# A change to a kernel

A Trainium2 kernel in Tile for eight cores. Each change is traced through the code before it is run; then its result is given, and at the end why.

## The reference

~~~python
import jax, jax.numpy as jnp
from jax import lax
import numpy as np
D_MODEL = 1024
BATCH = 1
SEQ = 1024
DEPTH = 1
MEM_LEN = 256
EXPAND = 2
D_MIX = EXPAND * D_MODEL
GLA_HEADS = 4
GLA_HEAD_K = 128
GLA_HEAD_V = 256
GLA_KEY_WIDTH = GLA_HEADS * GLA_HEAD_K
GLA_VAL_WIDTH = GLA_HEADS * GLA_HEAD_V
GLA_LOWRANK = 16
GLA_GATE_TAU = 16.0
HGRN_HEADS = 4
HGRN_HEAD_DIM = 128
HGRN_WIDTH = HGRN_HEADS * HGRN_HEAD_DIM
LB_FLOOR = 1e-30
XATTN_HEADS = 4
XATTN_HEAD_DIM = 128
XATTN_WIDTH = XATTN_HEADS * XATTN_HEAD_DIM
SPLIT_SIZES = (GLA_KEY_WIDTH, GLA_KEY_WIDTH, GLA_VAL_WIDTH, GLA_LOWRANK,
               HGRN_WIDTH, HGRN_WIDTH, HGRN_WIDTH,
               XATTN_WIDTH,
               D_MIX)
D_IN_PROJ = 6160
CHUNK = 16
NORM_EPS = 1e-6
kernel_name = "hybrid_gla_hgrn2_memxattn_parallel_heads"
def rms_norm(x, w):
    xf = x.astype(jnp.float32)
    y = xf * lax.rsqrt(jnp.mean(xf * xf, axis=-1, keepdims=True) + NORM_EPS)
    return (y * w.astype(jnp.float32)).astype(x.dtype)
def split_heads(t, n_heads):
    b, s, w = t.shape
    return t.reshape(b, s, n_heads, w // n_heads).transpose(0, 2, 1, 3)
def merge_heads(t):
    b, h, s, d = t.shape
    return t.transpose(0, 2, 1, 3).reshape(b, s, h * d)
def chunked_gated_linear_attention(q, k, v, log_g):
    b_, h_, s_, dk = q.shape
    dv = v.shape[-1]
    n = s_ // CHUNK
    qf = q.astype(jnp.float32).reshape(b_, h_, n, CHUNK, dk)
    kf = k.astype(jnp.float32).reshape(b_, h_, n, CHUNK, dk)
    vf = v.astype(jnp.float32).reshape(b_, h_, n, CHUNK, dv)
    bcum = jnp.cumsum(log_g.astype(jnp.float32).reshape(b_, h_, n, CHUNK, dk), axis=3)
    b_last = bcum[..., CHUNK - 1:CHUNK, :]
    causal = jnp.tril(jnp.ones((CHUNK, CHUNK), dtype=bool))[:, :, None]
    diff = bcum[..., :, None, :] - bcum[..., None, :, :]
    decay = jnp.where(causal, jnp.exp(jnp.where(causal, diff, 0.0)), 0.0)
    scores = jnp.einsum('bhnid,bhnjd,bhnijd->bhnij', qf, kf, decay)
    o_intra = jnp.einsum('bhnij,bhnjv->bhniv', scores, vf)
    chunk_kv = jnp.einsum('bhncd,bhncv->bhndv', kf * jnp.exp(b_last - bcum), vf)
    chunk_decay = jnp.exp(b_last[..., 0, :])
    def step(state, inp):
        dec, kv = inp
        return dec[..., None] * state + kv, state
    init = jnp.zeros((b_, h_, dk, dv), jnp.float32)
    _, states_prev = lax.scan(step, init, (jnp.moveaxis(chunk_decay, 2, 0), jnp.moveaxis(chunk_kv, 2, 0)))
    o_inter = jnp.einsum('bhncd,nbhdv->bhncv', qf * jnp.exp(bcum), states_prev)
    return (o_intra + o_inter).reshape(b_, h_, s_, dv)
def setup_float32(seed: int = 0) -> dict:
    key = jax.random.key(0)
    ks = jax.random.split(key, 14)
    f32 = jnp.float32
    nrm = lambda k, shape, scale: (jax.random.normal(k, shape, f32) * scale).astype(f32)
    return {
        "x": nrm(ks[0], (BATCH, SEQ, D_MODEL), 1.0),
        "mem": nrm(ks[1], (BATCH, MEM_LEN, D_MODEL), 1.0),
        "norm_w": 1.0 + nrm(ks[2], (DEPTH, D_MODEL), 0.1),
        "w_in": nrm(ks[3], (DEPTH, D_MODEL, D_IN_PROJ), D_MODEL ** -0.5),
        "gla_w_gate_up": nrm(ks[4], (DEPTH, GLA_LOWRANK, GLA_KEY_WIDTH), GLA_LOWRANK ** -0.5),
        "gla_b_gate": nrm(ks[5], (DEPTH, GLA_KEY_WIDTH), 0.1),
        "gla_norm_w": 1.0 + nrm(ks[6], (DEPTH, GLA_HEAD_V), 0.1),
        "hgrn_lower_bounds": nrm(ks[7], (DEPTH, HGRN_WIDTH), 0.5),
        "hgrn_norm_w": 1.0 + nrm(ks[8], (DEPTH, HGRN_HEAD_DIM), 0.1),
        "mem_norm_w": 1.0 + nrm(ks[9], (DEPTH, D_MODEL), 0.1),
        "w_mem_kv": nrm(ks[10], (DEPTH, D_MODEL, 2 * XATTN_WIDTH), D_MODEL ** -0.5),
        "xattn_norm_w": 1.0 + nrm(ks[11], (DEPTH, XATTN_HEAD_DIM), 0.1),
        "w_out": nrm(ks[12], (DEPTH, D_MIX, D_MODEL), D_MIX ** -0.5),
        "final_norm_w": 1.0 + nrm(ks[13], (D_MODEL,), 0.1),
    }
def reference_float32(x, mem, norm_w, w_in, gla_w_gate_up, gla_b_gate, gla_norm_w, hgrn_lower_bounds,
              hgrn_norm_w, mem_norm_w, w_mem_kv, xattn_norm_w, w_out, final_norm_w):
    dtype = x.dtype
    split_idx = [int(i) for i in np.cumsum(SPLIT_SIZES)[:-1]]
    lb_p = jax.nn.softmax(hgrn_lower_bounds.astype(jnp.float32), axis=0)
    lower_bounds = jnp.cumsum(lb_p, axis=0) - lb_p[0]
    for layer in range(DEPTH):
        h = rms_norm(x, norm_w[layer])
        proj = jnp.einsum('bsd,de->bse', h, w_in[layer])
        (gq, gk, gv, glr, hq, hf, hi, xq, gate) = jnp.split(proj, split_idx, axis=-1)
        glr_up = jnp.einsum('bsr,rk->bsk', glr, gla_w_gate_up[layer]) + gla_b_gate[layer]
        gla_log_a = jax.nn.log_sigmoid(glr_up.astype(jnp.float32)) / GLA_GATE_TAU
        gla_o = chunked_gated_linear_attention(
            split_heads(gq, GLA_HEADS) * (GLA_HEAD_K ** -0.5), split_heads(gk, GLA_HEADS),
            split_heads(gv, GLA_HEADS), split_heads(gla_log_a, GLA_HEADS))
        gla_o = merge_heads(rms_norm(gla_o, gla_norm_w[layer]))
        lb = lower_bounds[layer]
        zf = hf.astype(jnp.float32)
        hgrn_log_f = jnp.logaddexp(jnp.log(jnp.maximum(lb, LB_FLOOR)),
                                   jnp.log1p(-lb) + jax.nn.log_sigmoid(zf))
        hgrn_k = (1.0 - lb) * jax.nn.sigmoid(-zf)
        hgrn_o = chunked_gated_linear_attention(
            split_heads(hq, HGRN_HEADS), split_heads(hgrn_k, HGRN_HEADS),
            split_heads(hi, HGRN_HEADS), split_heads(hgrn_log_f, HGRN_HEADS))
        hgrn_o = merge_heads(rms_norm(hgrn_o, hgrn_norm_w[layer]))
        m = rms_norm(mem, mem_norm_w[layer])
        mkv = jnp.einsum('bmd,de->bme', m, w_mem_kv[layer])
        mk, mv = jnp.split(mkv, 2, axis=-1)
        s = jnp.einsum('bhsd,bhmd->bhsm', split_heads(xq, XATTN_HEADS).astype(jnp.float32),
                       split_heads(mk, XATTN_HEADS).astype(jnp.float32)) * (XATTN_HEAD_DIM ** -0.5)
        p = jax.nn.softmax(s, axis=-1)
        xo = jnp.einsum('bhsm,bhmd->bhsd', p, split_heads(mv, XATTN_HEADS).astype(jnp.float32))
        xo = merge_heads(rms_norm(xo, xattn_norm_w[layer]))
        mixed = jnp.concatenate([gla_o, hgrn_o, xo], axis=-1).astype(dtype)
        mixed = mixed * jax.nn.silu(gate)
        x = x + jnp.einsum('bse,ed->bsd', mixed, w_out[layer]).astype(dtype)
    return rms_norm(x, final_norm_w)
_drawn_inputs = setup_float32
def setup_float32(seed=0):
    import zlib
    import numpy as np
    out = dict(_drawn_inputs(seed))
    spreads = {}
    factors = {'gla_b_gate': 3.395}
    for name, (base, spread) in spreads.items():
        noise = np.random.default_rng([zlib.crc32(name.encode()), seed]).standard_normal(out[name].shape)
        drawn = base * np.exp(spread * noise) if base else spread * noise
        out[name] = __import__('jax').numpy.asarray(drawn.astype(out[name].dtype))
    for name, factor in factors.items():
        out[name] = (out[name] * factor).astype(out[name].dtype)
    return out
def setup_inputs():
    return {k: jnp.asarray(v).astype(jnp.bfloat16) for k, v in setup_float32(0).items()}
def reference(**inputs):
    out = reference_float32(**{k: v.astype(jnp.float32) for k, v in inputs.items()})
    return jax.tree.map(lambda v: v.astype(jnp.bfloat16), out)
~~~

## The kernel

This version passes the check below.

~~~python
import math
import concourse.bass as bass
from concourse import mybir
from concourse.kernels.custom_comms.operand import DstId, remote_transfer
from concourse.libnrt import PhysicalAddress, get_dma_mask_from_physical, logical_to_physical_core_id
BF = mybir.dt.bfloat16
F32 = mybir.dt.float32
AF = mybir.ActivationFunctionType
OP = mybir.AluOpType
EPS = 1e-6
LN_FLOOR = math.log(1e-30)
QSCALE = 128 ** -0.5
BIG = 1e30
SILU_MIN = -40.0
GROUPS = [list(range(8))]
S, D, NK = 1024, 1024, 8
C_GQ, C_GK, C_GV, C_LR, C_HQ, C_HF, C_HI, C_XQ, C_G = 0, 512, 1024, 2048, 2064, 2576, 3088, 3600, 4112
def input_shard_spec():
    return {}
class K:
    def __init__(self, tc, ins, outs):
        self.tc, self.nc, self.ins, self.outs = tc, tc.nc, ins, outs
    def consts(self, pool):
        nc = self.nc
        self.ident = pool.tile([128, 128], BF, name="ident")
        nc.gpsimd.memset(self.ident[:], 0.0)
        nc.gpsimd.affine_select(out=self.ident[:], in_=self.ident[:], pattern=[[-1, 128]], compare_op=OP.not_equal,
                                fill=1.0, base=0, channel_multiplier=1)
        self.eps = pool.tile([128, 1], F32, name="eps")
        nc.gpsimd.memset(self.eps[:], EPS)
        self.lnq = pool.tile([128, 1], F32, name="lnq")
        nc.gpsimd.memset(self.lnq[:], math.log(QSCALE))
        self.ones = pool.tile([128, 128], BF, name="ones")
        nc.gpsimd.memset(self.ones[:], 1.0)
        self.zeros = pool.tile([128, 512], F32, name="zeros")
        nc.gpsimd.memset(self.zeros[:], 0.0)
        self.mask = pool.tile([128, 128], mybir.dt.int16, name="mask")
        nc.gpsimd.memset(self.mask[:], 1)
        nc.gpsimd.affine_select(out=self.mask[:], in_=self.mask[:], pattern=[[1, 128]], compare_op=OP.is_ge,
                                fill=0.0, base=0, channel_multiplier=-1)
    def load_vectors(self, pool, psum, rows, into, at):
        nc = self.nc
        n = rows.shape[0]
        tp = psum.tile([128, 32], BF, name="tp")
        nc.tensor.transpose(tp[:, 0:n], rows[:], self.ident[0:n, 0:n])
        nc.vector.tensor_copy(into[:, at : at + n], tp[:, 0:n])
    def wslice(self, col, n):
        return self.ins["w_in"][0, :, bass.ds(col, n)].rearrange("(k p) c -> p k c", p=128)
    def load_w(self, pool, col, n, name, t=None):
        t = t or pool.tile([128, NK, n], BF, name=name)
        self.nc.sync.dma_start(out=t[:], in_=self.wslice(col, n))
        return t
    def norm_rows(self, x_sb, split, part=None):
        nc, scr = self.nc, self.sx
        junk = scr.tile([128, D], BF, name="junk")[:]
        rs = scr.tile([128, 1], F32, name="rs", bufs=8)[:]
        if split == 2:
            ss = scr.tile([128, 2], F32, name="ss")
            nc.scalar.activation(junk[:, 0:512], x_sb[:, 0:512], AF.Square, accum_out=ss[:, 0:1])
            nc.vector.scalar_tensor_tensor(junk[:, 512:D], x_sb[:, 512:D], 1.0, x_sb[:, 512:D], OP.mult, OP.mult,
                                           accum_out=ss[:, 1:2])
            nc.vector.tensor_tensor(rs, ss[:, 0:1], ss[:, 1:2], OP.add)
        elif split == 1:
            nc.vector.scalar_tensor_tensor(junk, x_sb, 1.0, x_sb, OP.mult, OP.mult, accum_out=rs)
        else:
            nc.scalar.activation(junk, x_sb, AF.Square, accum_out=rs)
        nc.scalar.activation(rs, rs, AF.Ln, bias=self.eps[:], scale=1.0 / D)
        nc.scalar.activation(rs, rs, AF.Exp, scale=-0.5)
        src = x_sb if part is None else part
        h = scr.tile([128, D], BF, name="h_sb", bufs=6)[:, 0 : src.shape[1]]
        nc.vector.tensor_scalar(h, src, rs, None, OP.mult)
        return h
    def transposed(self, psum, h, vec, dst, eng=None):
        nc = self.nc
        for j in range(2):
            tp = psum.tile([128, 4, 128], BF, name="tp")
            for k in range(4):
                nc.tensor.transpose(tp[:, k, :], h[:, (j * 4 + k) * 128 : (j * 4 + k + 1) * 128], self.ident[:])
            nc.vector.tensor_tensor(dst[:, j * 4 : j * 4 + 4, :], tp[:],
                                    vec[:, j * 4 : j * 4 + 4].unsqueeze(2).to_broadcast([128, 4, 128]), OP.mult)
    def x_tile(self, psum, i):
        self.transposed(psum, self.hs[i], self.vecn, self.hT0[:, :, i * 128 : (i + 1) * 128])
    def h_rhs(self, k, half):
        if half == 0:
            return self.hT0[:, k, :].rearrange("p (r s) -> p r s", r=4)
        return self.hT1[:, k // 4 * 4 : k // 4 * 4 + 4, k % 4, :]
    def h_lhsT(self, k, i):
        if i < 4:
            return self.hT0[:, k, i * 128 : (i + 1) * 128]
        return self.hT1[:, k // 4 * 4 + i - 4, k % 4, :]
    def proj(self, psum, w, half, name="pj"):
        nc = self.nc
        p = psum.tile([128, 512], F32, name=name)
        for k in range(NK):
            nc.tensor.matmul(p[:].rearrange("c (r s) -> c r s", r=4), lhsT=w[:, k, :], rhs=self.h_rhs(k, half),
                             start=k == 0, stop=k == NK - 1)
        return p
    def softplus_tail(self, scr, z):
        nc = self.nc
        a = scr.tile([128, 512], F32, name="sp_a")
        nc.scalar.activation(a[:], z, AF.Abs)
        nc.scalar.activation(a[:], a[:], AF.Exp, scale=-1.0)
        l = scr.tile([128, 512], F32, name="sp_l")
        nc.scalar.activation(l[:], a[:], AF.Ln, bias=1.0)
        return l
    def silu(self, one, scr, g, w, name):
        nc = self.nc
        gs = scr.tile([128, 512], BF, name="si_g")
        nc.vector.tensor_scalar(gs[:], g[:], SILU_MIN, None, OP.max)
        e = scr.tile([128, 512], F32, name="si_e")
        nc.scalar.activation(e[:], gs[:], AF.Exp, scale=-1.0)
        nc.scalar.activation(e[:], e[:], AF.Ln, bias=1.0)
        sg = scr.tile([128, 512], BF, name="si_s")
        nc.scalar.activation(sg[:], e[:], AF.Exp, scale=-1.0)
        out = one.tile([128, 512], BF, name=name)
        nc.vector.scalar_tensor_tensor(out[:], gs[:], w, sg[:], OP.mult, OP.mult)
        return out
    def head_sq(self, psum, scr, os, vector=False):
        nc = self.nc
        ssq = psum.tile([128, 512], F32, name="at")
        for b, o in enumerate(os):
            sq = scr.tile([128, 512], BF, name="ho_sq")
            if vector and b:
                nc.vector.tensor_copy(sq[:], o[:])
                nc.vector.tensor_tensor(sq[:], sq[:], sq[:], OP.mult)
            else:
                nc.scalar.activation(sq[:], o[:], AF.Square)
            nc.tensor.matmul(ssq[:], lhsT=self.ones[:], rhs=sq[:], start=b == 0, stop=b == len(os) - 1)
        return ssq
    def head_rs(self, scr, ssq, dv):
        rs = scr.tile([128, 512], F32, name="ho_rs")
        self.nc.scalar.activation(rs[:], ssq[:], AF.Ln, bias=self.eps[:], scale=1.0 / dv)
        self.nc.scalar.activation(rs[:], rs[:], AF.Exp, scale=-0.5)
        return rs
    def head_mul(self, scr, o, rs, sg, dst):
        nc = self.nc
        t = scr.tile([128, 512], BF, name="ho_t")
        nc.vector.tensor_tensor(t[:], o[:], rs[:], OP.mult)
        nc.vector.tensor_tensor(dst.rearrange("p (h n) b s -> p h n b s", h=2)[:, :, :, 0, :],
                                t[:].rearrange("p (n s) -> p n s", n=4).unsqueeze(1).to_broadcast([128, 2, 4, 128]),
                                sg[:].rearrange("p (n s) -> p n s", n=4).unsqueeze(1).to_broadcast([128, 2, 4, 128]), OP.mult)
    def head_out(self, psum, scr, os, sgs, dst, dv):
        rs = self.head_rs(scr, self.head_sq(psum, scr, os), dv)
        for b, (o, sg) in enumerate(zip(os, sgs)):
            self.head_mul(scr, o, rs, sg, dst[:, :, b : b + 1, :])
    def send_mix(self, sem, every, src):
        self.cc.remote_dma_broadcast_einops(every[:].rearrange("p r b s -> p r (b s)"), src.rearrange("p r b s -> p r (b s)"),
                                            remote_sem=self.cc.sems[sem], rearrange="R p S f -> S p R f")
    def arms(self):
        for arm in self.tc.SwitchCoreId([mybir.EngineType.Pool], n=128):
            lg = arm.logical
            rank = lg % 8
            node = arm.node_id_4 & 1 if hasattr(arm, "node_id_4") else 0
            phys = [logical_to_physical_core_id(lg - rank + r, node, trn_type="TRN2") for r in range(8)]
            yield rank, lambda to: PhysicalAddress.from_phys(phys[to]), lambda a, to: get_dma_mask_from_physical(phys[a], phys[to])
    def send(self, pa, mask, sem, src, dst):
        self.cc.remote_dma_fused([remote_transfer(dst_ids=[DstId(rid=pa.rid, pnc=pa.pnc)], dma_engine_mask=mask,
                                                  remote_sem=sem.sem, src=src, dst=dst)])
    def send_kv(self):
        for rank, pa, mask in self.arms():
            to = (rank + 4) % 8
            self.send(pa(to), mask(rank, to), self.cc.sems[5], self.kv[:], self.kvr[:])
    def wait_kv(self):
        for rank, pa, mask in self.arms():
            self.cc.wait_inc(self.cc.sems[5], bin(mask((rank + 4) % 8, rank)).count("1"), acquire=[self.kvr[:]])
    def x_queries(self, ppj, two, wxq, half):
        qp = self.proj(ppj, wxq, half)
        xq = two.tile([128, 512], BF, name="xq")
        self.nc.scalar.copy(xq[:], qp[:])
        return xq
    def x_scores(self, pat, two, xq, kv):
        nc = self.nc
        mx = two.tile([128, 4], F32, name="mx")
        sm = two.tile([128, 4], F32, name="sm")
        pr = two.tile([128, 4, 256], BF, name="pr", bufs=1)
        for m in range(2):
            sc = pat.tile([128, 2, 256], F32, name="at")
            for n in range(2):
                nn = m * 2 + n
                nc.tensor.matmul(sc[:, n, :], lhsT=xq[:, nn * 128 : nn * 128 + 128], rhs=kv[:, 0:256], start=True, stop=True)
            mm = mx[:, m * 2 : m * 2 + 2]
            nc.vector.tensor_reduce(mm, sc[:], mybir.AxisListType.X, OP.max)
            nc.vector.tensor_scalar(mm, mm, -QSCALE, None, OP.mult)
            for n in range(2):
                nn = m * 2 + n
                nc.scalar.activation(pr[:, nn, :], sc[:, n, :], AF.Exp, bias=mx[:, nn : nn + 1], scale=QSCALE,
                                     accum_out=sm[:, nn : nn + 1])
        nc.vector.reciprocal(sm[:], sm[:])
        for n in range(4):
            nc.vector.tensor_scalar(pr[:, n, :], pr[:, n, :], sm[:, n : n + 1], None, OP.mult)
        return pr
    def x_turn(self, ptp, two, pr):
        pT = two.tile([128, 2, 4, 128], BF, name="pT", bufs=1)
        for j in range(2):
            tp = ptp.tile([128, 4, 128], BF, name="tp")
            for n in range(4):
                self.nc.tensor.transpose(tp[:, n, :], pr[:, n, j * 128 : j * 128 + 128], self.ident[:])
            self.nc.scalar.copy(pT[:, j], tp[:])
        return pT
    def x_values(self, ppj, pT, kv):
        o = ppj.tile([128, 512], F32, name="pj")
        for j in range(2):
            self.nc.tensor.matmul(o[:], lhsT=kv[:, 256 + j * 128 : 384 + j * 128], rhs=pT[:, j].rearrange("p n s -> p (n s)"),
                                  start=j == 0, stop=j == 1)
        return o
def gla_role(kk, head):
    tc, nc, ins = kk.tc, kk.nc, kk.ins
    with tc.sbuf_pool(name="g1", bufs=1) as one, tc.sbuf_pool(name="g2", bufs=2) as two, \
            tc.psum_pool(name="gtp", bufs=2) as ptp, tc.psum_pool(name="gpj", bufs=4) as ppj, \
            tc.psum_pool(name="gat", bufs=2) as pat:
        wv = one.tile([128, NK, 272], BF, name="wv")
        nc.sync.dma_start(out=wv[:, :, 256:272], in_=kk.wslice(C_LR, 16))
        nc.sync.dma_start(out=wv[:, :, 0:256], in_=kk.wslice(C_GV + head * 256, 256))
        wup = one.tile([17, 128], BF, name="wup")
        nc.sync.dma_start(out=wup[0:16, :], in_=ins["gla_w_gate_up"][0, :, bass.ds(head * 128, 128)])
        nc.sync.dma_start(out=wup[16:17, :], in_=ins["gla_b_gate"][0:1, bass.ds(head * 128, 128)])
        wg = kk.load_w(one, C_G + head * 256, 256, "wg")
        wk = kk.load_w(one, C_GK + head * 128, 128, "wk", kk.wlate)
        wq = kk.load_w(one, C_GQ + head * 128, 128, "wq")
        wxq = kk.load_w(one, C_XQ + head * 128, 128, "wxq")
        wxg = kk.load_w(one, C_G + 1536 + head * 128, 128, "wxg")
        kk.load_wout()
        vsb = one.tile([128, 8, 256], BF, name="vsb")
        mine1 = [one.tile([128, 8, 1, 128], BF, name=f"mine1{b}") for b in range(2)]
        lrs = one.tile([128, 8, 16], BF, name="lrs")
        lrT = one.tile([17, S], BF, name="lrT")
        nc.gpsimd.memset(lrT[:], 1.0)
        pall = one.tile([128, 9], F32, name="pall")
        nc.vector.memset(pall[:], 0.0)
        cs, eqs, eks, gs, sgs, qts, kts, As, kTs = [], [], [], [], [[], []], [], [], [], []
        def v_stage(half):
            for i in range(half * 4, half * 4 + 4):
                if i < 3:
                    kk.x_tile(ptp, i + 1)
                pv = ppj.tile([128, 512], F32, name="pj")
                for k in range(NK):
                    nc.tensor.matmul(pv[:, 0:272], lhsT=kk.h_lhsT(k, i), rhs=wv[:, k, :], start=k == 0, stop=k == NK - 1)
                nc.vector.tensor_copy(lrs[:, i, :], pv[:, 256:272])
                nc.scalar.copy(vsb[:, i, :], pv[:, 0:256])
        def z_stage(half):
            lp = ptp.tile([16, 4, 128], BF, name="tp")
            for n in range(4):
                nc.tensor.transpose(lp[:, n, :], lrs[:, half * 4 + n, :], kk.ident[:])
            nc.vector.tensor_copy(lrT[0:16, half * 512 : half * 512 + 512], lp[:].rearrange("p n s -> p (n s)"))
            z = pat.tile([128, 512], F32, name="at")
            nc.tensor.matmul(z[:], lhsT=wup[:], rhs=lrT[:, half * 512 : half * 512 + 512], start=True, stop=True)
            l = kk.softplus_tail(two, z[:])
            lf = two.tile([128, 512], F32, name="lf")
            nc.vector.scalar_tensor_tensor(lf[:], z[:], 0.0, l[:], OP.min, OP.subtract)
            c = one.tile([128, 4, 128], F32, name=f"c{half}")
            cf = c[:].rearrange("p n s -> p (n s)")
            nc.vector.tensor_tensor_scan(cf, lf[:], kk.zeros[:], 0.0 if half == 0 else cs[0][:, 3, 127:128], OP.add, OP.add)
            cs.append(c)
            d = two.tile([128, 4, 128], F32, name="d")
            nc.vector.tensor_tensor(d[:], c[:], c[:, :, 63:64].to_broadcast([128, 4, 128]), OP.subtract)
            df = d[:].rearrange("p n s -> p (n s)")
            eq = one.tile([128, 512], F32, name=f"eq{half}")
            nc.scalar.activation(eq[:], df, AF.Exp, bias=kk.lnq[:], scale=1.0 / 16)
            ek = one.tile([128, 512], F32, name=f"ek{half}")
            nc.scalar.activation(ek[:], df, AF.Exp, scale=-1.0 / 16)
            nc.vector.tensor_copy(pall[:, 1 + half * 4 : 5 + half * 4], c[:, :, 63])
            g = one.tile([128, 4], F32, name=f"g{half}")
            nc.vector.tensor_tensor(g[:], pall[:, 1 + half * 4 : 5 + half * 4], pall[:, half * 4 : 4 + half * 4], OP.subtract)
            nc.scalar.activation(g[:], g[:], AF.Exp, scale=1.0 / 16)
            eqs.append(eq), eks.append(ek), gs.append(g)
        def gate(half, b):
            gp = kk.proj(ppj, wg[:, :, b * 128 : b * 128 + 128], half)
            sgs[half].append(kk.silu(one, two, gp, kk.vecn[:, 16 + b : 17 + b], f"sg{half}{b}"))
        def qk(half):
            kp = kk.proj(ppj, wk, half)
            kt = one.tile([128, 4, 128], BF, name=f"kt{half}")
            nc.vector.scalar_tensor_tensor(kt[:].rearrange("p n s -> p (n s)"), eks[half][:], BIG, kp[:], OP.min, OP.mult)
            qp = kk.proj(ppj, wq, half)
            qt = one.tile([128, 4, 128], BF, name=f"qt{half}")
            nc.vector.scalar_tensor_tensor(qt[:].rearrange("p n s -> p (n s)"), eqs[half][:], BIG, qp[:], OP.min, OP.mult)
            kts.append(kt), qts.append(qt)
        def turn_keys(half):
            kt = kts[half]
            tp = ptp.tile([128, 4, 128], BF, name="tp")
            for n in range(4):
                nc.tensor.transpose(tp[:, n, :], kt[:, n, :], kk.ident[:])
            kT = one.tile([128, 4, 128], BF, name=f"kT{half}")
            nc.scalar.copy(kT[:], tp[:])
            kTs.append(kT)
        def scores(half):
            kt, qt = kts[half], qts[half]
            at = pat.tile([128, 512], F32, name="at")
            for n in range(4):
                nc.tensor.matmul(at[:, n * 128 : n * 128 + 128], lhsT=kt[:, n, :], rhs=qt[:, n, :], start=True, stop=True)
            a = one.tile([128, 4, 128], BF, name=f"a{half}")
            nc.gpsimd.memset(a[:], 0.0)
            nc.vector.copy_predicated(a[:], kk.mask[:].unsqueeze(1).to_broadcast([128, 4, 128]),
                                      at[:].rearrange("p (n s) -> p n s", n=4))
            As.append(a)
        sbs = [None] * 9
        state = [None]
        def states(half):
            kT = kTs[half]
            for m in range(2):
                kv = ppj.tile([128, 2, 256], F32, name="pj")
                for n in range(2):
                    nc.tensor.matmul(kv[:, n, :], lhsT=kT[:, m * 2 + n, :], rhs=vsb[:, half * 4 + m * 2 + n, :],
                                     start=True, stop=True)
                for n in range(2):
                    ch = half * 4 + m * 2 + n
                    if ch == 7:
                        break
                    g = gs[ch // 4][:, ch % 4 : ch % 4 + 1]
                    u, u2 = state[0], two.tile([128, 256], F32, name="u")
                    if u is None:
                        nc.vector.tensor_copy(u2[:], kv[:, n, :])
                    else:
                        nc.vector.scalar_tensor_tensor(u2[:], u[:], g, kv[:, n, :], OP.mult, OP.add)
                    state[0] = u2
                    if ch % 4 < 3:
                        next_state(ch + 1)
        def next_state(ch):
            sb = one.tile([128, 256], BF, name=f"sb{ch}")
            nc.scalar.activation(sb[:], state[0][:], AF.Copy, scale=gs[ch // 4][:, ch % 4 : ch % 4 + 1])
            sbs[ch] = sb
        def values(half):
            qt, a = qts[half], As[half]
            os = [ppj.tile([128, 512], F32, name="pj") for _ in range(2)]
            for n in range(4):
                ch = half * 4 + n
                for b in range(2):
                    o = os[b][:, n * 128 : n * 128 + 128]
                    nc.tensor.matmul(o, lhsT=vsb[:, ch, b * 128 : b * 128 + 128], rhs=a[:, n, :],
                                     start=True, stop=ch == 0)
                    if ch > 0:
                        nc.tensor.matmul(o, lhsT=sbs[ch][:, b * 128 : b * 128 + 128], rhs=qt[:, n, :], start=False, stop=True)
            return os
        with tc.manual_schedule(engines={mybir.EngineType.PE}):
            v_stage(0)
        z_stage(0)
        gate(0, 0)
        gate(0, 1)
        v_stage(1)
        z_stage(1)
        qk(0)
        turn_keys(0)
        scores(0)
        states(0)
        gate(1, 0)
        kk.head_out(pat, two, values(0), sgs[0], kk.mine[:], 256)
        kk.send_mix(1, kk.every, kk.mine[:])
        kk.wait_kv()
        next_state(4)
        with tc.manual_schedule(engines={mybir.EngineType.PE}):
            xq = kk.x_queries(ppj, two, wxq, 1)
            qk(1)
            turn_keys(1)
            pr = kk.x_scores(pat, two, xq, kk.kvr)
            xsg = kk.silu(one, two, kk.proj(ppj, wxg, 1), kk.vecn[:, 19:20], "xsg")
            states(1)
            scores(1)
            gate(1, 1)
            pT = kk.x_turn(ptp, two, pr)
            os = values(1)
        kk.wait_first()
        with tc.manual_schedule(engines={mybir.EngineType.PE, mybir.EngineType.Activation, mybir.EngineType.DVE}):
            ssq = kk.head_sq(pat, two, os, vector=True)
            xo = kk.x_values(ppj, pT, kk.kvr)
            first = kk.OutFirst(ppj)
            first.run(4)
            rs = kk.head_rs(two, ssq, 256)
            ssq = kk.head_sq(pat, two, [xo])
            rsx = kk.head_rs(two, ssq, 128)
            for b in range(2):
                kk.head_mul(two, os[b], rs, sgs[1][b], mine1[b][:])
                kk.send_mix(6 + b, kk.every1[b], mine1[b][:])
            kk.head_mul(two, xo, rsx, xsg, kk.minex[:])
            kk.send_mix(2, kk.everyx, kk.minex[:])
            first.run(16)
            first.add()
def hx_role(kk, head):
    tc, nc, ins = kk.tc, kk.nc, kk.ins
    with tc.sbuf_pool(name="h1", bufs=1) as one, tc.sbuf_pool(name="h2", bufs=2) as two, \
            tc.psum_pool(name="htp", bufs=2) as ptp, tc.psum_pool(name="hpj", bufs=4) as ppj, \
            tc.psum_pool(name="hat", bufs=2) as pat:
        whi = kk.load_w(one, C_HI + head * 128, 128, "whi")
        whf = kk.load_w(one, C_HF + head * 128, 128, "whf")
        mss = []
        for i in range(2):
            ms = one.tile([128, D], BF, name=f"ms{i}")
            nc.sync.dma_start(out=ms[:], in_=ins["mem"][0, i * 128 : (i + 1) * 128, :])
            mss.append(ms)
        wmk = [kk.wlate, one.tile([128, NK, 128], BF, name="wmv")]
        for j in range(2):
            nc.sync.dma_start(out=wmk[j][:],
                              in_=ins["w_mem_kv"][0, :, bass.ds(j * 512 + head * 128, 128)].rearrange("(k p) c -> p k c", p=128))
        wxq = kk.load_w(one, C_XQ + head * 128, 128, "wxq")
        whq = kk.load_w(one, C_HQ + head * 128, 128, "whq")
        wxg = kk.load_w(one, C_G + 1536 + head * 128, 128, "wxg")
        whg = kk.load_w(one, C_G + 1024 + head * 128, 128, "whg")
        kk.load_wout()
        mT = one.tile([128, NK, 256], BF, name="mT")
        def turn_memory(i):
            kk.transposed(ptp, hm[i], kk.vecn[:, 8:16], mT[:, :, i * 128 : (i + 1) * 128])
        def memory_kv():
            pm = ppj.tile([128, 512], F32, name="pj")
            for k in range(NK):
                nc.tensor.matmul(pm[:, 0:256], lhsT=wmk[0][:, k, :], rhs=mT[:, k, :], start=k == 0, stop=k == NK - 1)
            nc.vector.tensor_copy(kk.kv[:, 0:256], pm[:, 0:256])
            pm = ppj.tile([128, 512], F32, name="pj")
            for j in range(2):
                for k in range(NK):
                    nc.tensor.matmul(pm[:, j * 128 : j * 128 + 128], lhsT=mT[:, k, j * 128 : j * 128 + 128],
                                     rhs=wmk[1][:, k, :], start=k == 0, stop=k == NK - 1)
            nc.vector.tensor_copy(kk.kv[:, 256:512], pm[:, 0:256])
            kk.send_kv()
        vsb = one.tile([128, 8, 128], BF, name="vsb")
        pall = one.tile([128, 33], F32, name="pall")
        nc.vector.memset(pall[:], 0.0)
        kis = []
        for I in (1, 2):
            t = one.tile([128, 4, 4, 32], BF, name=f"ki{I}")
            nc.gpsimd.memset(t[:], 0.0)
            kis.append(t)
        c = one.tile([128, 1 + S], F32, name="c")
        nc.vector.memset(c[:, 0:1], 0.0)
        st, sgh, sgx, pTs = [], [], [], []
        def v_tile(pv, half, n):
            for k in range(NK):
                nc.tensor.matmul(pv[:, n * 128 : n * 128 + 128], lhsT=kk.h_lhsT(k, half * 4 + n), rhs=whi[:, k, :],
                                 start=k == 0, stop=k == NK - 1)
        def v_stage(half):
            pv = ppj.tile([128, 512], F32, name="pj")
            for n in range(4):
                v_tile(pv, half, n)
            nc.scalar.copy(vsb[:, half * 4 : half * 4 + 4, :], pv[:].rearrange("p (n v) -> p n v", n=4))
        def z_stage(half):
            zp = kk.proj(ppj, whf, half)
            z = two.tile([128, 512], F32, name="z")
            nc.vector.tensor_scalar(z[:], zp[:], LN_FLOOR, None, OP.max)
            l = kk.softplus_tail(two, z[:])
            lf = two.tile([128, 512], F32, name="lf")
            nc.vector.scalar_tensor_tensor(lf[:], z[:], 0.0, l[:], OP.min, OP.subtract)
            c0 = half * 512
            cf = c[:, 1 + c0 : 513 + c0]
            nc.vector.tensor_tensor_scan(cf, lf[:], kk.zeros[:], c[:, c0 : c0 + 1], OP.add, OP.add)
            c3 = cf.rearrange("p (n s) -> p n s", n=16)
            pv = pall[:, 1 + half * 16 : 17 + half * 16]
            nc.vector.tensor_copy(pv, c3[:, :, 15])
            pb = c3[:, :, 15:16].to_broadcast([128, 16, 32])
            d = two.tile([128, 16, 32], F32, name="d")
            nc.vector.tensor_tensor(d[:], c3, pb, OP.subtract)
            eq = one.tile([128, 512], F32, name=f"eq{half}")
            nc.scalar.activation(eq[:], d[:].rearrange("p n s -> p (n s)"), AF.Exp)
            nc.gpsimd.tensor_tensor(z[:], z[:], c[:, c0 : c0 + 512], OP.add)
            du = two.tile([128, 16, 32], F32, name="du")
            nc.vector.tensor_tensor(du[:], z[:].rearrange("p (n s) -> p n s", n=16), pb, OP.subtract)
            kt = one.tile([128, 4, 4, 32], BF, name=f"kt{half}")
            ktf = kt[:].rearrange("p n j s -> p (n j s)")
            nc.scalar.activation(ktf, du[:].rearrange("p n s -> p (n s)"), AF.Exp, scale=-1.0)
            nc.vector.tensor_scalar(ktf, ktf, BIG, None, OP.min)
            F = one.tile([128, 4, 3, 4], F32, name=f"F{half}")
            p4 = pv.rearrange("p (n j) -> p n j", n=4)
            nc.gpsimd.tensor_tensor(F[:], p4[:, :, 1:4].unsqueeze(3).to_broadcast([128, 4, 3, 4]),
                                    p4.unsqueeze(2).to_broadcast([128, 4, 3, 4]), OP.subtract)
            Ff = F[:].rearrange("p n i j -> p (n i j)")
            nc.gpsimd.tensor_scalar(Ff, Ff, 0.0, None, OP.min)
            nc.scalar.activation(Ff, Ff, AF.Exp)
            fq = one.tile([128, 4, 4], F32, name=f"fq{half}")
            prev = pall[:, half * 16 : half * 16 + 16].rearrange("p (n j) -> p n j", n=4)[:, :, 0:1]
            nc.vector.tensor_tensor(fq[:], p4, prev.to_broadcast([128, 4, 4]), OP.subtract)
            nc.scalar.activation(fq[:], fq[:], AF.Exp)
            st.append((kt, eq, F, fq))
        state = [None]
        def hq_stage(half):
            kt, eq, F, fq = st[half]
            qp = kk.proj(ppj, whq, half)
            qt = two.tile([128, 4, 4, 32], BF, name="qt")
            nc.vector.scalar_tensor_tensor(qt[:].rearrange("p n j s -> p (n j s)"), eq[:], BIG, qp[:], OP.min, OP.mult)
            qs = two.tile([128, 4, 4, 32], BF, name="qs")
            nc.gpsimd.tensor_tensor(qs[:].rearrange("p n j s -> p (n j) s"), qt[:].rearrange("p n j s -> p (n j) s"),
                                    fq[:].rearrange("p n j -> p (n j)").unsqueeze(2).to_broadcast([128, 16, 32]), OP.mult)
            return qt, qs
        ubs = [None] * 9
        def next_state(ch):
            ub = one.tile([128, 128], BF, name=f"ub{ch}")
            nc.scalar.copy(ub[:], state[0][:])
            ubs[ch] = ub
        def hgrn_keys(half):
            kt, eq, F, fq = st[half]
            k3 = two.tile([128, 4, 4, 32], BF, name="k3")
            kI = [kt, kis[0], kis[1], k3]
            for I in (3, 2, 1):
                w = I + 1
                (nc.gpsimd if I == 1 else nc.vector).tensor_tensor(kI[I][:, :, 0:w, :], kt[:, :, 0:w, :],
                                        F[:, :, I - 1, 0:w].unsqueeze(3).to_broadcast([128, 4, w, 32]), OP.mult)
            return kI
        def hgrn_turn(kI):
            tp = ptp.tile([128, 4, 128], BF, name="tp")
            for n in range(4):
                nc.tensor.transpose(tp[:, n, :], kI[3][:, n].rearrange("p j s -> p (j s)"), kk.ident[:])
            kT = two.tile([128, 4, 128], BF, name="kT")
            nc.scalar.copy(kT[:], tp[:])
            return kT
        def hgrn_scores(half, kI, qt):
            at = pat.tile([128, 512], F32, name="at")
            for n in range(4):
                for I in range(4):
                    nc.tensor.matmul(at[:, n * 128 + I * 32 : n * 128 + I * 32 + 32],
                                     lhsT=kI[I][:, n].rearrange("p j s -> p (j s)"), rhs=qt[:, n, I, :], start=True, stop=True)
            a = one.tile([128, 4, 128], BF, name=f"a{half}")
            nc.gpsimd.memset(a[:], 0.0)
            nc.vector.copy_predicated(a[:], kk.mask[:].unsqueeze(1).to_broadcast([128, 4, 128]),
                                      at[:].rearrange("p (n s) -> p n s", n=4))
            return a
        def hgrn_states(half, kT):
            kt, eq, F, fq = st[half]
            kv = ppj.tile([128, 4, 128], F32, name="pj")
            for n in range(4):
                nc.tensor.matmul(kv[:, n, :], lhsT=kT[:, n, :], rhs=vsb[:, half * 4 + n, :], start=True, stop=True)
            for n in range(4):
                ch = half * 4 + n
                if ch == 7:
                    break
                u, u2 = state[0], two.tile([128, 128], F32, name="u")
                if u is None:
                    nc.vector.tensor_copy(u2[:], kv[:, n, :])
                else:
                    nc.vector.scalar_tensor_tensor(u2[:], u[:], fq[:, n, 3:4], kv[:, n, :], OP.mult, OP.add)
                state[0] = u2
                next_state(ch + 1)
        def hgrn_values(half, a, qs):
            o = ppj.tile([128, 512], F32, name="pj")
            for n in range(4):
                ch = half * 4 + n
                on = o[:, n * 128 : n * 128 + 128]
                nc.tensor.matmul(on, lhsT=vsb[:, ch, :], rhs=a[:, n, :], start=True, stop=ch == 0)
                if ch > 0:
                    nc.tensor.matmul(on, lhsT=ubs[ch][:], rhs=qs[:, n].rearrange("p j s -> p (j s)"), start=False, stop=True)
            return o
        def hgrn_out(half, o):
            kk.head_out(pat, two, [o], [sgh[half]], kk.minex[:] if half else kk.mine[:, :, 0:1, :], 128)
        def gates(w, col, half, name, into):
            into.append(kk.silu(one, two, kk.proj(ppj, w, half), kk.vecn[:, col : col + 1], name))
        hm = []
        with tc.manual_schedule(engines={mybir.EngineType.PE, mybir.EngineType.Activation, mybir.EngineType.DVE}):
            pv = ppj.tile([128, 512], F32, name="pj")
            hm.append(kk.norm_rows(mss[0][:], 0))
            kk.x_tile(ptp, 1)
            v_tile(pv, 0, 0)
            hm.append(kk.norm_rows(mss[1][:], 0))
            kk.x_tile(ptp, 2)
            v_tile(pv, 0, 1)
            kk.x_tile(ptp, 3)
            v_tile(pv, 0, 2)
            turn_memory(0)
            v_tile(pv, 0, 3)
            nc.scalar.copy(vsb[:, 0:4, :], pv[:].rearrange("p (n v) -> p n v", n=4))
        with tc.manual_schedule(engines={mybir.EngineType.PE}):
            z_stage(0)
            turn_memory(1)
            v_stage(1)
            memory_kv()
            xq = kk.x_queries(ppj, two, wxq, 0)
            kI = hgrn_keys(0)
            qt, qs = hq_stage(0)
            pr = kk.x_scores(pat, two, xq, kk.kv)
            kT = hgrn_turn(kI)
            z_stage(1)
            gates(wxg, 19, 0, "xsg0", sgx)
            a = hgrn_scores(0, kI, qt)
            hgrn_states(0, kT)
            gates(whg, 18, 0, "hsg0", sgh)
            pT = kk.x_turn(ptp, two, pr)
            oh = hgrn_values(0, a, qs)
            ox = kk.x_values(ppj, pT, kk.kv)
            hgrn_out(0, oh)
            kk.head_out(pat, two, [ox], [sgx[0]], kk.mine[:, :, 1:2, :], 128)
            kk.send_mix(1, kk.every, kk.mine[:])
            qt, qs1 = hq_stage(1)
            kI = hgrn_keys(1)
            gates(whg, 18, 1, "hsg1", sgh)
            kT = hgrn_turn(kI)
            a = hgrn_scores(1, kI, qt)
            hgrn_states(1, kT)
            kk.wait_first()
            hgrn_out(1, hgrn_values(1, a, qs1))
            kk.send_mix(2, kk.everyx, kk.minex[:])
            first = kk.OutFirst(ppj)
            first.run(16)
            first.add()
def kernel(tc, ins, outs):
    nc = tc.nc
    kk = K(tc, ins, outs)
    with tc.sbuf_pool(name="base", bufs=1) as base, tc.sbuf_pool(name="sx", bufs=2) as kk.sx:
        kk.xt = [base.tile([128, D], BF, name=f"xt{i}") for i in range(4)]
        for i in range(4):
            nc.sync.dma_start(out=kk.xt[i][:], in_=ins["x"][0, i * 128 : (i + 1) * 128, :])
        nc.scalar.preload_act_table_set("natural_log_exp_and_others")
        vrows = base.tile([20, 128], BF, name="nrows")
        for name, at, n in (("norm_w", 0, 8), ("mem_norm_w", 8, 8), ("gla_norm_w", 16, 2), ("hgrn_norm_w", 18, 1),
                            ("xattn_norm_w", 19, 1)):
            nc.scalar.dma_start(out=vrows[at : at + n, :], in_=ins[name][0].rearrange("(k p) -> k p", p=128))
        kk.consts(base)
        pid = nc.partition_id()
        head = pid % 4
        cb = (pid // 4) * 512
        xi = base.tile([128, D], BF, name="xi")
        nc.sync.dma_start(out=xi[:], in_=ins["x"][0, bass.ds(head * 128 + 512, 128), :])
        xh = base.tile([128, 512], BF, name="xh")
        nc.sync.dma_start(out=xh[:], in_=ins["x"][0, bass.ds(head * 128 + 512, 128), bass.ds(cb, 512)])
        hrows = base.tile([4, 128], BF, name="hrows")
        nc.sync.dma_start(out=hrows[:], in_=ins["norm_w"][0, bass.ds(cb, 512)].rearrange("(k p) -> k p", p=128))
        kk.hT0 = base.tile([128, NK, 512], BF, name="hT0")
        kk.hT1 = base.tile([128, 8, 4, 128], BF, name="hT1")
        kk.mine = base.tile([128, 8, 2, 128], BF, name="mine")
        kk.minex = base.tile([128, 8, 1, 128], BF, name="minex")
        kk.every = base.tile([128, 8, 2, 128], BF, name="every")
        kk.every1 = [base.tile([128, 8, 1, 128], BF, name=f"every1{b}") for b in range(2)]
        kk.everyx = base.tile([128, 8, 1, 128], BF, name="everyx")
        kk.wlate = base.tile([128, NK, 128], BF, name="wlate")
        kk.kv = base.tile([128, 512], BF, name="kv")
        kk.kvr = base.tile([128, 512], BF, name="kvr")
        kk.vecn = base.tile([128, 20], F32, name="vecn")
        own = base.tile([128, 4, 128], BF, name="own")
        vech = base.tile([128, 4], F32, name="vech")
        wo = base.tile([128, 8, 2, 512], BF, name="wo")
        xo = [base.tile([128, 512], BF, name=f"xo{j}") for j in range(2)]
        fw = base.tile([128, 512], BF, name="fw")
        y0 = base.tile([128, 512], F32, name="y0")
        yb = [base.tile([128, 514], BF, name=f"yb{j}") for j in range(2)]
        gath = [base.tile([128, 8, 514], BF, name=f"gath{j}") for j in range(2)]
        def load_wout():
            w = ins["w_out"][0]
            nc.gpsimd.tensor_copy(wo[0:1, :, :, 0:1], kk.hT1[0:1, :, 0:2, 0:1])
            for b in range(2):
                nc.sync.dma_start(out=wo[:, 0:4, b, :], in_=w[0:1024, bass.ds(cb, 512)].rearrange("(r b p) d -> p b r d", b=2, p=128)[:, b])
            for b in range(2):
                nc.sync.dma_start(out=wo[:, 4:8, b, :],
                                  in_=w[1024 + b * 512 : 1536 + b * 512, bass.ds(cb, 512)].rearrange("(r p) d -> p r d", p=128))
            for j in range(2):
                nc.sync.dma_start(out=xo[j][:], in_=ins["x"][0, bass.ds((pid % 4) * 128 + j * 512, 128), bass.ds(cb, 512)])
            nc.sync.dma_start(out=fw[:], in_=ins["final_norm_w"][bass.ds(cb, 512)].unsqueeze(0).to_broadcast([128, 512]))
        kk.load_wout = load_wout
        def out_rows(fo, j, p=None):
            y = y0 if j == 0 else fo.tile([128, 512], F32, name="y", bufs=1)
            if j:
                nc.vector.tensor_tensor(y[:], p[:], xo[j][:], OP.add)
            junk = fo.tile([128, 512], BF, name="yjunk", bufs=1)
            ss = fo.tile([128, 1], F32, name="yss")
            nc.scalar.activation(junk[:], y[:], AF.Square, accum_out=ss[:])
            nc.vector.tensor_tensor(yb[j][:, 0:512], y[:], fw[:], OP.mult)
            nc.vector.tensor_copy(yb[j][:, 512:513], ss[:])
            nc.vector.tensor_tensor(yb[j][:, 513:514], ss[:], yb[j][:, 512:513], OP.subtract)
            for rank, pa, mask in kk.arms():
                kk.send(pa(0), mask(rank, 0), kk.cc.sems[3 + j], yb[j][:], gath[j][:, rank, :])
        class OutFirst:
            def __init__(self, psum):
                self.p, self.at = psum.tile([128, 512], F32, name="pj"), 0
            def run(self, n):
                for e in range(self.at, min(self.at + n, 16)):
                    nc.tensor.matmul(self.p[:], lhsT=kk.every[:, e // 2, e % 2, :], rhs=wo[:, e // 2, e % 2, :],
                                     start=e == 0, stop=e == 15)
                self.at = min(self.at + n, 16)
            def add(self):
                nc.vector.tensor_tensor(y0[:], self.p[:], xo[0][:], OP.add)
        kk.OutFirst = OutFirst
        kk.wait_first = lambda: kk.cc.wait_inc(kk.cc.sems[1], 16, acquire=[kk.every[:]])
        def wait_rows(j):
            for rank, pa, mask in kk.arms():
                if rank == 0:
                    kk.cc.wait_inc(kk.cc.sems[3 + j], sum(bin(mask(r, 0)).count("1") for r in range(8)), acquire=[gath[j][:]])
        def finish_rows(fo, j):
            g = gath[j]
            fin = fo.tile([128, 4, D], BF, name="fin")
            sv = fo.tile([128, 8], F32, name="sv")
            nc.vector.tensor_tensor(sv[:], g[:, :, 512], g[:, :, 513], OP.add)
            rs = fo.tile([128, 4], F32, name="rs")
            nc.vector.tensor_tensor(rs[:], sv[:, 0:4], sv[:, 4:8], OP.add)
            nc.scalar.activation(rs[:], rs[:], AF.Ln, bias=kk.eps[:], scale=1.0 / D)
            nc.scalar.activation(rs[:], rs[:], AF.Exp, scale=-0.5)
            for t in range(4):
                dst = fin[:, t].rearrange("p (h f) -> p h f", h=2)
                src = g[:].rearrange("p (h t) f -> p t h f", h=2)[:, t, :, 0:512]
                if t < 3:
                    nc.vector.tensor_scalar(dst, src, rs[:, t : t + 1], None, OP.mult)
                else:
                    nc.scalar.activation(dst, src, AF.Copy, scale=rs[:, t : t + 1])
            for t in range(2):
                (nc.sync, nc.scalar)[t].dma_start(out=outs[0][0, j * 512 + t * 256 : j * 512 + t * 256 + 256].rearrange("(t p) d -> p t d", p=128),
                                                  in_=fin[:, t * 2 : t * 2 + 2, :])
        with tc.collective(replica_groups=GROUPS, shared_outs=[kk.hT1[:], kk.kvr[:]] + [t[:] for t in [kk.every, kk.everyx] + kk.every1 + gath],
                           sems=8) as kk.cc:
            cc = kk.cc
            with tc.psum_pool(name="px", bufs=2) as px:
                kk.load_vectors(base, px, vrows, kk.vecn, 0)
                kk.hs = [kk.norm_rows(kk.xt[0][:], 2), kk.norm_rows(kk.xt[1][:], 0)]
                h = kk.norm_rows(xi[:], 0, xh[:])
                kk.x_tile(px, 0)
                kk.load_vectors(base, px, hrows, vech, 0)
                kk.hs += [kk.norm_rows(kk.xt[i][:], 0) for i in (2, 3)]
                tp = px.tile([128, 4, 128], BF, name="tp")
                for k in range(4):
                    nc.tensor.transpose(tp[:, k, :], h[:, k * 128 : (k + 1) * 128], kk.ident[:])
                nc.vector.tensor_tensor(own[:], tp[:], vech[:].unsqueeze(2).to_broadcast([128, 4, 128]), OP.mult)
            inc = cc.remote_dma_broadcast_einops(kk.hT1[:].rearrange("p r k s -> p r (k s)"), own[:].rearrange("p k s -> p (k s)"),
                                                 remote_sem=cc.sems[0], repeat="R p f -> S p R f")
            nc.gpsimd.tensor_copy(kk.wlate[0:1, 0, 0:1], own[0:1, 0, 0:1])
            cc.wait_inc(cc.sems[0], inc, acquire=[kk.hT1[:]])
            with tc.If(pid < 4) as cmp:
                gla_role(kk, head)
            with cmp.Else():
                hx_role(kk, head)
            with tc.psum_pool(name="po", bufs=2) as po, tc.sbuf_pool(name="fo", bufs=2) as fo:
                out_rows(fo, 0)
                p = po.tile([128, 512], F32, name="po")
                for b in range(2):
                    cc.wait_inc(cc.sems[6 + b], 8, acquire=[kk.every1[b][:]])
                    for r in range(4):
                        nc.tensor.matmul(p[:], lhsT=kk.every1[b][:, r, 0, :], rhs=wo[:, r, b, :], start=b + r == 0, stop=False)
                cc.wait_inc(cc.sems[2], 16, acquire=[kk.everyx[:]])
                for r in range(8):
                    nc.tensor.matmul(p[:], lhsT=kk.everyx[:, r, 0, :], rhs=wo[:, 4 + r % 4, 1 - r // 4, :], start=False, stop=r == 7)
                out_rows(fo, 1, p)
                for j in range(2):
                    wait_rows(j)
                    with tc.If(pid == 0):
                        finish_rows(fo, j)
~~~

## The check

Each version is built for the chip and then run in the instruction-level simulator with its race detector on. The run must end, and the outputs must be finite and agree with the reference within bounds. A version can fail by a data race, a semaphore race, a deadlock, NaN or inf, wrong values, a read of memory that it has not written, or a refusal by the build. The simulator fills memory that was never written with NaN and refuses most reads of bytes that still belong to an earlier tile. Tile gives a tile its slot at its first write; tiles of one tag take their slots in the order in which the code first writes them, while other ready work may be reordered; a deadlock over slots is found when the kernel is built. The race detector takes semaphore waits and drains, with what follows from them, as order. Queue order serves between TensorE's matmuls and transposes, except in the row-tile case below; on another engine it does not order a compute instruction's write after an earlier compute instruction's read, whatever the distance. It also counts as data races, when nothing orders them, two engines on one PSUM bank and 32-partition quadrant, reads included; two matmuls from different row tiles of one tiling mode into one bank and quadrant; and two Pool instructions in which different Q7 cores both read or both write the same 16 partitions, the cores being counted from each operand's start partition. A wait on an engine's compute instruction covers its earlier compute instructions. Most reads of SBUF or PSUM bytes last written under another tensor's name are refused, padding included.

## Change 1, to the kernel above

~~~diff
--- before.py
+++ after.py
@@ -642,11 +642,8 @@
             if j:
                 nc.vector.tensor_tensor(y[:], p[:], xo[j][:], OP.add)
             junk = fo.tile([128, 512], BF, name="yjunk", bufs=1)
-            ss = fo.tile([128, 1], F32, name="yss")
-            nc.scalar.activation(junk[:], y[:], AF.Square, accum_out=ss[:])
+            nc.scalar.activation(junk[:], y[:], AF.Square, accum_out=yb[j][:, 512:514].bitcast(F32))
             nc.vector.tensor_tensor(yb[j][:, 0:512], y[:], fw[:], OP.mult)
-            nc.vector.tensor_copy(yb[j][:, 512:513], ss[:])
-            nc.vector.tensor_tensor(yb[j][:, 513:514], ss[:], yb[j][:, 512:513], OP.subtract)
             for rank, pa, mask in kk.arms():
                 kk.send(pa(0), mask(rank, 0), kk.cc.sems[3 + j], yb[j][:], gath[j][:, rank, :])
         class OutFirst:
@@ -668,9 +665,8 @@
         def finish_rows(fo, j):
             g = gath[j]
             fin = fo.tile([128, 4, D], BF, name="fin")
-            sv = fo.tile([128, 8], F32, name="sv")
-            nc.vector.tensor_tensor(sv[:], g[:, :, 512], g[:, :, 513], OP.add)
             rs = fo.tile([128, 4], F32, name="rs")
+            sv = g[:, :, 512:514].bitcast(F32)[:, :, 0]
             nc.vector.tensor_tensor(rs[:], sv[:, 0:4], sv[:, 4:8], OP.add)
             nc.scalar.activation(rs[:], rs[:], AF.Ln, bias=kk.eps[:], scale=1.0 / D)
             nc.scalar.activation(rs[:], rs[:], AF.Exp, scale=-0.5)
@@ -681,9 +677,9 @@
                     nc.vector.tensor_scalar(dst, src, rs[:, t : t + 1], None, OP.mult)
                 else:
                     nc.scalar.activation(dst, src, AF.Copy, scale=rs[:, t : t + 1])
-            for t in range(2):
-                (nc.sync, nc.scalar)[t].dma_start(out=outs[0][0, j * 512 + t * 256 : j * 512 + t * 256 + 256].rearrange("(t p) d -> p t d", p=128),
-                                                  in_=fin[:, t * 2 : t * 2 + 2, :])
+            for t in range(4):
+                r0 = j * 512 + t * 128
+                (nc.scalar if t == 3 else nc.sync).dma_start(out=outs[0][0, r0 : r0 + 128, :], in_=fin[:, t, :])
         with tc.collective(replica_groups=GROUPS, shared_outs=[kk.hT1[:], kk.kvr[:]] + [t[:] for t in [kk.every, kk.everyx] + kk.every1 + gath],
                            sems=8) as kk.cc:
             cc = kk.cc
~~~

### Trace

1. The diff, hunk by hunk.
- `out_rows`: the `yss` tile goes. The Square's `accum_out` becomes `yb[j][:, 512:514].bitcast(F32)`. Two DVE instructions, which wrote columns 512 and 513 as a high and a low bf16 part, go.
- `finish_rows`, first part: the `sv` tile and its add go. `sv` becomes a view, `g[:, :, 512:514].bitcast(F32)[:, :, 0]`, of `gath[j]`.
- `finish_rows`, second part: two output DMAs of two row tiles each become four of one row tile. Tiles t = 0, 1, 2 go on sync and t = 3 on scalar.
- No PSUM bank and no collective semaphore changes. In pool `fo`, the tags `yss` and `sv` vanish.

2. Is the new accumulator operand legal in shape and address? `yb[j]` is `[128, 514]` bf16, a row of 1028 bytes. Columns 512:514 are bytes 1024 to 1027, so two bf16 elements become one F32 and the view is `[128, 1]`. The row step of 514 bf16 becomes 257 F32, a whole number. 1024 is a multiple of 4, and Tile pads SBUF allocations to 32×128B, so the element address is a multiple of 4. The Trainium skill's SBUF page asks that an operand start at a multiple of the element size of the dtype by which it is accessed, and F32 there meets this. The view starts at partition 0, as do `y` and `junk`. The accumulator dtype is still F32, as with `ss`, so nothing is accumulated at lower precision than before.

3. Does the accumulator add onto old bytes of `yb`? The old `ss` came from `fo.tile(...)` with no memset before `accum_out=ss[:]`, and its value was then used directly. If the instruction added to old contents, a fresh never-written tile would have failed the check, in a version that passes. The instruction therefore overwrites, and `yb[j]` needs no clearing. Each `yb[j]` is a separate `base` tile and `out_rows` runs once for each j, so no earlier sum is in it.

4. Who writes all of `yb[j]` before the send? Columns 0:512 are written by `nc.vector.tensor_tensor(yb[j][:, 0:512], y[:], fw[:], OP.mult)`. Columns 512:514 are written by ACT through `accum_out`. Together that is 514 columns, the whole `yb[j][:]`. No hole is left by the removal of the two DVE writes.

5. Is the send ordered after both engines? Before, DVE wrote the last three pieces, so a wait on DVE covered everything. Now ACT writes the last four bytes and DVE writes the rest, which needs two waits. The send names `yb[j][:]` as `src`, and Tile derives read-after-write dependencies from tile access history for every engine. The accumulator output was already a tracked write: the old `tensor_copy(yb[j][:, 512:513], ss[:])` on DVE relied on it across engines, with no handwritten wait. The bitcast keeps the tile, so the access falls in `yb[j]`'s history. ACT and DVE write disjoint bytes, 1024:1028 against 0:1024, so their mutual order is free.

6. `y` for j = 0 is `y0`, written by `first.add()` in both roles; for j = 1 it is the add from PSUM. ACT and DVE both read it, which was so before. `junk` with `bufs=1` is written by ACT both times, unchanged.

7. Do the bits survive the transfer? `send` copies `yb[j][:]` bf16 to `gath[j][:, rank, :]` bf16, 514 elements each. Source and destination dtype are equal, so there is no cast, and the four bytes land as they were. For rank r they land at byte 1028·r + 1024: r = 0 gives 1024, r = 3 gives 4108, r = 7 gives 8220. All are multiples of 4.

8. The view on the receiver: `g[:, :, 512:514]` is `[128, 8, 2]` with steps 514 and 1. As F32 it is `[128, 8, 1]` with a step of 257, and `[:, :, 0]` gives `[128, 8]`. `sv[:, 0:4]` reads ranks 0 to 3 and `sv[:, 4:8]` ranks 4 to 7. Ranks r and r + 4 share a row tile and hold the two column halves, since `cb = (pid // 4) * 512`. The sum for row tile t is therefore rank t plus rank t + 4, as before. Both SBUF inputs of the DVE add start at partition 0, so no quadrant rule is touched, and the output `rs` is F32 `[128, 4]`.

9. Is that read ordered after the arrival? `wait_rows(j)` waits on `sems[3 + j]` with `acquire=[gath[j][:]]`, and `finish_rows` runs after it under `pid == 0`. The view lies in `gath[j]`, under the same name. The number of sends and their masks have not changed, so the count still closes.

10. Can the raw low half be taken for a NaN? The low 16 bits of an F32 sum, read as bf16, have all exponent bits set in about one value in 256. With 128 rows, 8 ranks and 2 passes there are 2048 such words, so about eight would look like Inf or NaN as bf16. Which instruction reads them as bf16? Only the remote copy does. The DVE add reads F32, and the `src` of the four scale instructions stops at `0:512`. A plain copy does no arithmetic on them, and the F32 values are finite positive sums. Whether the simulator tests the values of a same-dtype copy is not in the printed lines and the Trainium skill does not say. This remains a real residue, not a shown fault.

11. Values: the old pair of bf16 parts carried about 16 bits of the sum; the new word carries full F32. The result can only move toward the reference.

12. Output DMAs: `r0 = j * 512 + t * 128`. For j = 0 the rows are 0, 128, 256, 384; for j = 1 they are 512, 640, 768, 896. Each takes `fin[:, t, :]`, `[128, 1024]` bf16, into `[128, 1024]` of the output. The old form put tile t·2 + u at row t·256 + u·128, which is the same placement. All 1024 rows are written once and no two DMAs overlap.

13. Order of those DMAs: tiles 0 to 2 are written by DVE and read by sync DMAs; tile 3 is written by ACT and read by a DMA issued on ACT. Issue order alone would not prove completion, but Tile tracks the reads of `fin` and adds waits, same engine included where needed. `fin` has two slots for the two passes, so no slot is reused.

14. Space shrinks by the small tags `yss` and `sv`. No wait was tied by hand to the removed DVE instructions.

15. The riskiest access is the F32 sum stored in the bf16 rows. It is closed by the equal dtypes of `yb[j][:]` and `gath[j][:, rank, :]` and the 4-byte offsets. What is left is a value test on the copied low halves, which would show as NaN on the way. The forecast is that the version passes.

Verdict before the run: it passes the check (chance of passing: 73 in 100).

### Result

The version produced NaN or inf.

~~~text
concourse.bass_interp.WorkerFailure: Worker process crashed during simulation: 2 (exit code 1), 6 (exit code 1), 7 (exit code 1)
Worker 2 raised bass_rust.NonfiniteError: yb0_163 has 2 nan elements, 0.0030398832684824903%
(The other workers' errors are in this exception's `raised`, and on stderr.)
~~~

## Trying a fix

Step 10 found it: worker 2's `yb0_163` has 2 NaN among 128 × 514 = 65792 bf16 elements, 0.00304 percent, likely low halves tested at the send. Every word needs F32 type along the path, so `yb` and `gath` become F32 and the products a bf16 view.

~~~diff
--- before.py
+++ after.py
@@ -624,6 +624,6 @@
         fw = base.tile([128, 512], BF, name="fw")
         y0 = base.tile([128, 512], F32, name="y0")
-        yb = [base.tile([128, 514], BF, name=f"yb{j}") for j in range(2)]
-        gath = [base.tile([128, 8, 514], BF, name=f"gath{j}") for j in range(2)]
+        yb = [base.tile([128, 257], F32, name=f"yb{j}") for j in range(2)]
+        gath = [base.tile([128, 8, 257], F32, name=f"gath{j}") for j in range(2)]
         def load_wout():
             w = ins["w_out"][0]
@@ -643,6 +643,6 @@
                 nc.vector.tensor_tensor(y[:], p[:], xo[j][:], OP.add)
             junk = fo.tile([128, 512], BF, name="yjunk", bufs=1)
-            nc.scalar.activation(junk[:], y[:], AF.Square, accum_out=yb[j][:, 512:514].bitcast(F32))
-            nc.vector.tensor_tensor(yb[j][:, 0:512], y[:], fw[:], OP.mult)
+            nc.scalar.activation(junk[:], y[:], AF.Square, accum_out=yb[j][:, 256:257])
+            nc.vector.tensor_tensor(yb[j][:].bitcast(BF)[:, 0:512], y[:], fw[:], OP.mult)
             for rank, pa, mask in kk.arms():
                 kk.send(pa(0), mask(rank, 0), kk.cc.sems[3 + j], yb[j][:], gath[j][:, rank, :])
@@ -667,5 +667,5 @@
             fin = fo.tile([128, 4, D], BF, name="fin")
             rs = fo.tile([128, 4], F32, name="rs")
-            sv = g[:, :, 512:514].bitcast(F32)[:, :, 0]
+            sv = g[:, :, 256]
             nc.vector.tensor_tensor(rs[:], sv[:, 0:4], sv[:, 4:8], OP.add)
             nc.scalar.activation(rs[:], rs[:], AF.Ln, bias=kk.eps[:], scale=1.0 / D)
@@ -673,5 +673,5 @@
             for t in range(4):
                 dst = fin[:, t].rearrange("p (h f) -> p h f", h=2)
-                src = g[:].rearrange("p (h t) f -> p t h f", h=2)[:, t, :, 0:512]
+                src = g[:].bitcast(BF).rearrange("p (h t) f -> p t h f", h=2)[:, t, :, 0:512]
                 if t < 3:
                     nc.vector.tensor_scalar(dst, src, rs[:, t : t + 1], None, OP.mult)
~~~

As F32, words 0 to 255 each hold two bf16 products; the exponent lies in the finite upper product, so none reads as NaN or Inf, and word 256 is the finite sum. Rows stay 1028 bytes, and sends and counts are unchanged. The risk is a build refusal of the F32 to bf16 views or a value test that reads `gath` by another type; both seem small. Chance of passing: 87 in 100.

The patched version passed the check.

The run confirms that F32 operands along the path satisfy the value test; it was not run on a chip. The program moves the same bytes as before, so the patch only quiets the check and gives up nothing of the change. "Every word needs F32 type along the path" is too strong: the products are still written and read as bf16. The run does not show which access was refused; the send stays a likely reader.

## Why change 1 failed

The rule is the check's: an access such as this send must read no NaN or inf in its elements, as the dtype of the access gives them. The low 16 bits of a finite F32 are arbitrary mantissa bits and can form a bf16 NaN. Before the change, columns 512 and 513 each held a finite bf16 part.

On a chip the same-dtype copy would move these bits unchanged and `finish_rows` would read them back as F32; only the checker objects (not run).

The trace in hindsight. Step 10 reached the cause and then let it go with "This remains a real residue, not a shown fault". It left open whether a copy without arithmetic is tested, and the forecast leaned on its not being tested. The check as printed fails a version in which NaN or inf turns up, and the send's operand held such elements as declared. The patched version sends the same bytes under F32 and passes, so the dtype decided the case.

The count of eight was sound: 2048 words over eight cores and two passes give about half a word per core and pass. Step 11's claim that the old pair carried about 16 bits is sound too, but it misses that the split kept each stored element a finite bf16. Its line that the result can only move toward the reference claims too much: a more exact sum need not bring the rounded output closer. Step 15 called the access closed by the equal dtypes, but those keep only the bits: both were bf16, the dtype in which the low halves can be NaN.

To carry over. When an F32 value is stored through a bitcast into a tile declared bf16, check every later access that views those bytes as bf16, plain sends included, since the low half can read as NaN or inf there; declaring the tile F32 is safe for packed finite bf16 pairs.
